# A change to a kernel

A Trainium2 kernel in raw Bass. Each change is traced through the code before it is run; then its result is given, and at the end why.

## The inputs

From the reference program:

~~~python
D_MODEL = 1024
BATCH = 1
SEQ = 512
DEPTH = 2
CHUNK = 64
Q_BLOCK = 128
A_WIDTH = D_MODEL // 2
A_HEADS = 4
A_DK = A_WIDTH // A_HEADS
A_DV = A_WIDTH // A_HEADS
B_WIDTH = D_MODEL - A_WIDTH
B_HEADS = 4
B_HEAD_DIM = B_WIDTH // (2 * B_HEADS)
EVEN_IN = 4 * A_WIDTH + 3 * B_WIDTH
C_HEADS = 16
C_HEAD_DIM = D_MODEL // C_HEADS
ODD_IN = 4 * D_MODEL + C_HEADS
D_FF = -(-8 * D_MODEL // (3 * 256)) * 256
N_EVEN = (DEPTH + 1) // 2
N_ODD = DEPTH // 2
ALPHA = (2 * DEPTH) ** 0.25
BETA = (8 * DEPTH) ** -0.25
MASK_VALUE = -1e30
kernel_name = "hybrid_hgrn2_diffattn_fox_deepnorm"
F32 = jnp.float32
_drawn_inputs = setup_inputs
def setup_inputs(seed: int = 0) -> dict:
    key = jax.random.key(seed)
    ks = jax.random.split(key, 21)
    nrm = lambda k, shape, s: jax.random.normal(k, shape, F32) * s
    d_in = D_MODEL ** -0.5
    return {
        "x": nrm(ks[0], (BATCH, SEQ, D_MODEL), 1.0),
        "even_w_in": nrm(ks[1], (N_EVEN, D_MODEL, EVEN_IN), d_in),
        "even_w_out": nrm(ks[2], (N_EVEN, D_MODEL, D_MODEL), d_in * BETA),
        "hgrn_lb_logits": nrm(ks[3], (N_EVEN, A_WIDTH), 0.1),
        "diff_lq1": nrm(ks[4], (N_EVEN, B_HEAD_DIM), 0.1),
        "diff_lk1": nrm(ks[5], (N_EVEN, B_HEAD_DIM), 0.1),
        "diff_lq2": nrm(ks[6], (N_EVEN, B_HEAD_DIM), 0.1),
        "diff_lk2": nrm(ks[7], (N_EVEN, B_HEAD_DIM), 0.1),
        "hgrn_norm_g": 1.0 + nrm(ks[8], (N_EVEN, A_DV), 0.02),
        "diff_norm_g": 1.0 + nrm(ks[9], (N_EVEN, 2 * B_HEAD_DIM), 0.02),
        "fox_w_in": nrm(ks[10], (N_ODD, D_MODEL, ODD_IN), d_in),
        "fox_w_out": nrm(ks[11], (N_ODD, D_MODEL, D_MODEL), d_in * BETA),
        "fox_b_f": 2.0 + nrm(ks[12], (N_ODD, C_HEADS), 0.1),
        "fox_qnorm_g": 1.0 + nrm(ks[13], (N_ODD, C_HEAD_DIM), 0.02),
        "fox_knorm_g": 1.0 + nrm(ks[14], (N_ODD, C_HEAD_DIM), 0.02),
        "ffn_w1": nrm(ks[15], (DEPTH, D_MODEL, 2 * D_FF), d_in),
        "ffn_w2": nrm(ks[16], (DEPTH, D_FF, D_MODEL), D_FF ** -0.5 * BETA),
        "ln1_g": 1.0 + nrm(ks[17], (DEPTH, D_MODEL), 0.02),
        "ln1_b": nrm(ks[18], (DEPTH, D_MODEL), 0.02),
        "ln2_g": 1.0 + nrm(ks[19], (DEPTH, D_MODEL), 0.02),
        "ln2_b": nrm(ks[20], (DEPTH, D_MODEL), 0.02),
    }
def setup_inputs(seed=0):
    import zlib
    import numpy as np
    out = dict(_drawn_inputs(seed))
    spreads = {}
    factors = {'diff_lq1': 3.054,
     'diff_lk1': 8.0,
     'diff_lq2': 8.0,
     'diff_lk2': 3.491,
     'hgrn_norm_g': 8.0,
     'diff_norm_g': 8.0,
     'fox_b_f': 64.0,
     'fox_qnorm_g': 8.0,
     'fox_knorm_g': 8.0}
    for name, (base, spread) in spreads.items():
        noise = np.random.default_rng([zlib.crc32(name.encode()), seed]).standard_normal(out[name].shape)
        drawn = base * np.exp(spread * noise) if base else spread * noise
        out[name] = __import__('jax').numpy.asarray(drawn.astype(out[name].dtype))
    for name, factor in factors.items():
        out[name] = (out[name] * factor).astype(out[name].dtype)
    return out
~~~

## The kernel

This version passes the check below. Parts that the changes do not touch are left out, as marked.

~~~python
import math
from contextlib import ExitStack
import concourse.bass as bass
from concourse import mybir
F32 = mybir.dt.float32
F32R = mybir.dt.float32r
BF16 = mybir.dt.bfloat16
U16 = mybir.dt.uint16
ALU = mybir.AluOpType
ACT = mybir.ActivationFunctionType
AX_X = mybir.AxisListType.X
P = 128
D = 1024
TS = 512
NT = TS // P
KD = D // P
DEPTH = 2
AH = 4
FH = 16
HD = 64
CHUNK = 64
HA = HD + 2
D_FF = 2816
NF = D_FF // P
ALPHA = (2 * DEPTH) ** 0.25
LAM_INIT = 0.8 - 0.6 * math.exp(-0.3 * 0)
LEVELS = [64, 32, 16, 8, 4, 2, 1]
SLOT = 2048
RAW = 2
RING = 3
PIECES = 4
FOX_ORDER = [("q", 0), ("k", 0), ("v", 0), ("q", 1), ("k", 1), ("v", 1), ("q", 2), ("k", 2),
             ("q", 3), ("k", 3), ("g", 0), ("g", 1)]
FOX_FIRST = 3
QUARTER = 4 * NT
TINY = 2.0 ** -64
LN_EXP = "natural_log_exp_and_others"
def weight_chunks(w):
    out = []
    def feature_major(stage, m, n0):
        out.append((stage, [(0, m[:, n0:n0 + 256].rearrange("(k p) n -> p k n", p=P), KD, 256)], KD * 256))
    def token_major(stage, m, n0, k0, nk, width=512):
        src = m[k0 * P:(k0 + nk) * P, n0:n0 + width].rearrange("(k p) n -> p k n", p=P)
        out.append((stage, [(0, src, nk, width)], nk * width))
    def columns(stage, m, n0):
        token_major(stage, m, n0, 0, 4)
        token_major(stage, m, n0, 4, 4)
    def tail(l, mixer_out):
        for half in range(2):
            columns(f"out{l}", mixer_out, half * 512)
        for j in range(NF):
            w1 = w["ffn_w1"][l].rearrange("(k p) n -> p k n", p=P)
            out.append((f"up{l}", [(0, w1[:, :, j * P:(j + 1) * P], KD, P),
                                   (KD * P, w1[:, :, D_FF + j * P:D_FF + (j + 1) * P], KD, P)], SLOT))
        for half in range(2):
            k0 = 0
            for nk in [2, 4, 4, 4, 4, 4]:
                token_major(f"down{l}", w["ffn_w2"][l], half * 512, k0, nk)
                k0 += nk
# ... lines 60 to 80 left out
def build(nc, w, out):
    chunks = weight_chunks(w)
# ... lines 83 to 85 left out
    with ExitStack() as ctx:
        top = [-(-nc.sbuf_base // 32) * 32]
        def at(name, shape, dt, offset):
            return nc.alloc_sbuf_tensor_at(name, shape, dt, offset=offset)
        def place(name, free, dt, size):
            t = at(name, [P, *free], dt, top[0])
            n = size
            for f in free:
                n *= f
            top[0] += -(-n // 32) * 32
            return t
        x_res = place("x_res", [NT, D], F32, 4)
# ... lines 98 to 102 left out
        ident = place("ident", [P], F32, 4)
# ... lines 104 to 112 left out
        def take(name, free, dt, at_el):
            t = at(name, [P, *free], dt, arena + 4 * at_el)
            n = 1
            for f in free:
                n *= f
            return t, at_el + n
# ... lines 119 to 153 left out
        assert e <= 2 * NF * TS, e
        top[0] = arena + 2 * NF * TS * 4
        assert top[0] <= nc.sbuf_top, (top[0], nc.sbuf_top)
        banks = ctx.enter_context(nc.psum_tensor("banks", [P, 8, 512], F32))
        psum = [banks[:, b, :] for b in range(8)]
        def sem(name):
            return ctx.enter_context(nc.semaphore(name))
        w_loaded = [sem(f"w_loaded{i}") for i in range(RAW)]
        hi_ready, lo_ready, w_used = sem("hi_ready"), sem("lo_ready"), sem("w_used")
        consts_in, x_in, out_done = sem("consts_in"), sem("x_in"), sem("out_done")
        lam_in = sem("lam_in")
        bank_full = [sem(f"bank{b}_full") for b in range(8)]
        freed = {"act": [sem(f"bank{b}_read_act") for b in range(8)],
                 "dve": [sem(f"bank{b}_read_dve") for b in range(8)]}
        act_step, dve_step = sem("act_step"), sem("dve_step")
        T_hi, T_lo = sem("T_hi"), sem("T_lo")
        S = {}
        def named(*names):
            for n in names:
                S[n] = sem(n)
        named("norm_done", "o_ready", "var_ready", "root_ready", "silu_done", "h_hi", "h_lo", "h_mul",
              "arena_free", "sig_done", "q_done", "gate_done", "i_done", "bq_done", "bk_done", "bv_done",
# ... lines 176 to 178 left out
              "f_arg", "f_exp", "f_ln", "logf_done", "c_done", "sq_done", "qvar", "qroot", "qn_done", "qn_used",
              "qA_done", "v_done", "g_done", "act_free", "fmax", "fexp", "fturn", "fpT", "fpv", "ffin")
        chunk_used = {}
        PAIR = {(t, t): t for t in range(NT)} | {(0, 1): 4, (1, 2): 5, (2, 3): 6, (0, 2): 7, (1, 3): 8, (0, 3): 9}
        uses, bank_count, last = {}, [0] * 8, [None] * 8
        read_count = {"act": [0] * 8, "dve": [0] * 8}
        rows = [w[n][l:l + 1, :] for l in range(DEPTH) for n in ("ln1_g", "ln1_b", "ln2_g", "ln2_b")]
        n_masks = 2 + len(LEVELS)
        masks_f32 = bkT[:, :, :].rearrange("p h n -> p (h n)")[:, 0:n_masks * P].rearrange("p (m n) -> p m n", n=P)
        consts = [(ident[:, :], w["c_ident"]), (masks_f32, w["c_masks"]),
                  (gains[:, 0:1], w["hgrn_norm_g"].rearrange("o d -> d o")),
                  (gains[:, 1:2], w["diff_norm_g"].rearrange("o d -> d o")),
                  (gains[0:HD, 4:5], w["fox_qnorm_g"].rearrange("o d -> d o")),
                  (gains[0:HD, 5:6], w["fox_knorm_g"].rearrange("o d -> d o")),
                  (gains[0:FH, 6:7], w["fox_b_f"].rearrange("o d -> d o")),
                  (gains[HD:P, 4:6], w["c_ones"][HD:P, :]), (gains[0:FH, 2:4], w["c_ones"][0:FH, :]),
                  ]
        consts += [(gains[:, 8 + h:9 + h], w["hgrn_lb_logits"][:, h * P:(h + 1) * P].rearrange("o d -> d o"))
                   for h in range(AH)]
        consts += [(ln_rows[i:i + 1, :], row) for i, row in enumerate(rows)]
        lam_loads = [(spans, w["c_spans"])]
        lam_loads += [(lam_rows[:, i * HD:(i + 1) * HD], w[n][0:1, :].to_broadcast([P, HD]))
                     for i, n in enumerate(("diff_lq1", "diff_lk1", "diff_lq2", "diff_lk2"))]
        N_CONSTS = len(consts)
        block = ctx.enter_context(nc.Block())
        def chunk_at(stage, i=0):
            return stage_chunks[stage][i]
        def hi(c, a, n):
            return w_hi[c % RING][:, a:a + n]
        def lo(c, a, n):
            return w_lo[c % RING][:, a:a + n]
# ... lines 210 to 234 left out
        D_UNITS = AH * NT
        gate_pieces = [(c, p) for c in stage_chunks["a_g"] for p in range(PIECES)]
        GATE_AT = len(gate_pieces) + 1
        ROOT_LAG = 2
        fox_pieces = [(c, p) for name, i in FOX_ORDER for c in stage_chunks[f"fox{name}{i}"] for p in range(PIECES)]
        n_first = PIECES * sum(len(stage_chunks[f"fox{name}{i}"]) for name, i in FOX_ORDER[:FOX_FIRST])
        fox_slots = [(piece, None) for piece in fox_pieces[:n_first]]
        F_UNITS = 4 * QUARTER
        share = (len(fox_pieces) - n_first) // 4
        for j in range(4):
            between = fox_pieces[n_first + j * share:n_first + (j + 1) * share]
            for i in range(QUARTER):
                a, b = (min(n * share // (QUARTER - 2), share) for n in (i, i + 1))
                fox_slots.append((between[a] if b > a else None, QUARTER * j + i))
        fox_slots += [(None, F_UNITS + i) for i in range(3)]
        GATE0_AT = 3 * QUARTER + 10
        def heads_at(i):
            if not 0 <= i < len(fox_slots) or fox_slots[i][0] is None:
                return None
            c, p = fox_slots[i][0]
            stage = chunks[c][0]
            if stage[3] not in "qk":
                return None
            part, j = "qk".index(stage[3]), int(stage[4])
            return part, j, p, (2 * j + part) * NT + p
        def group_at(i):
            if not 0 <= i < len(fox_slots) or fox_slots[i][0] is None:
                return None
            c, p = fox_slots[i][0]
            stage = chunks[c][0]
            return (stage, p) if stage[3] in "vg" and stage_chunks[stage][1] == c else None
        def nth(kinds, u):
            return sum(1 for k, _, _ in units[:u] if k in kinds)
        MM = ("diag", "level", "kdec", "kdec2")
        EXP = ("level", "qdec", "kdec")
        DEC = ("level", "qdec", "kdec", "kdec2")
        def groups_of(c):
            stage = chunks[c][0]
            i = stage_chunks[stage].index(c)
            if stage in ("a_f", "a_q", "b_q", "b_k"):
                return [(stage, 2 * i), (stage, 2 * i + 1)]
            if i % 2 == 1:
                return [(stage, t) for t in range(NT)]
            return []
        def dec_buf(n):
            return o_even[:, 2 + n % 2, 512:D]
        def lf_buf(h):
            return o_even[:, h, 512:D]
        def exp_buf(n):
            return o_even[:, n % 2, 512:D]
        def halves(ap, b):
            return ap.rearrange("p (n two b) -> p n two b", two=2, b=b)
        def fox_gate(half, t):
            return v_all[:, t, 0:512] if half == 0 else qA[:, 0, t, :]
        def silu_buf(j):
            return silu_g[:, j, :]
        def h_buf(j):
            return psum[4 + j % 2]
        @block.tensor
        def _(pe):
            mm = nc.tensor.matmul
            def open_bank(key, bank, reader):
                if last[bank]:
                    who, count = last[bank]
                    pe.wait_ge(freed[who][bank], count)
                read_count[reader][bank] += 1
                bank_count[bank] += 1
                last[bank] = (reader, read_count[reader][bank])
                uses[key] = (bank, bank_count[bank], reader)
                return psum[bank]
            def close_bank(key, ins):
                ins.then_inc(bank_full[uses[key][0]], 1)
            def used_with_bank(c, key):
                chunk_used[c] = (bank_full[uses[key][0]], uses[key][1])
            alone = [0]
            def used_alone(c, ins):
                ins.then_inc(w_used, 1)
                alone[0] += 1
                chunk_used[c] = (w_used, alone[0])
            gid = [0]
            def next_gemm_bank():
                gid[0] += 1
                return (gid[0] - 1) % 4
            def products(acc, l_hi, l_lo, r_hi, r_lo, first, final):
                mm(acc, l_hi, r_lo, start=first, stop=False)
                mm(acc, l_lo, r_hi, start=False, stop=False)
                return mm(acc, l_hi, r_hi, start=False, stop=final)
            def weights_in(c):
                pe.wait_ge(hi_ready, c + 1)
                pe.wait_ge(lo_ready, c + 1)
# ... lines 325 to 364 left out
            def columns(stage, reader, src_hi=xT_hi, src_lo=xT_lo):
                a, b = stage_chunks[stage]
                yield from token_chunk(a, reader, src_hi, src_lo, 0, True, False)
                yield from token_chunk(b, reader, src_hi, src_lo, 4, False, True)
            def drain(pieces):
                for _ in pieces:
                    pass
            turns = [0]
            def turn_tile(tag, t, src, ready, first_bank):
                for r in range(2):
                    if r == 0:
                        ready()
                    key = (tag, t, r)
                    acc = open_bank(key, first_bank + r, "dve")
                    for j in range(4):
                        f = (4 * r + j) * P
                        ins = nc.tensor.transpose(acc[:, j * P:(j + 1) * P], src[:, t, f:f + P], ident[:, :])
                    close_bank(key, ins)
            def wait_tiles(n):
                pe.wait_ge(T_hi, 2 * n)
                pe.wait_ge(T_lo, 2 * n)
            pe.wait_ge(consts_in, 16 * N_CONSTS)
            for t in range(NT):
                turn_tile("x", t, x_res, lambda: pe.wait_ge(x_in, 16), 2 * t)
            turned_tiles = [NT]
            def norm_tail(tag, step, src_tiles):
                for t in range(NT + 2):
                    if t < NT:
                        src_tiles(t)
                    if t >= 2:
                        n = step * NT + t - 1
                        turn_tile(tag, t - 2, x_res, lambda: pe.wait_ge(S["norm_done"], n), (0, 0, 2, 4)[t - 2])
                turned_tiles[0] += NT
            def mixer_out(l):
                o = o_even if l == 0 else o_fox
                for t in range(NT):
                    turn_tile(f"o{l}", t, o, lambda: pe.wait_ge(S["o_ready"], l * NT + t + 1), 2 * (t % 2))
                turned_tiles[0] += NT
                wait_tiles(turned_tiles[0])
                a, b, c2, d2 = stage_chunks[f"out{l}"]
                drain(token_chunk(a, "dve", xT_hi, xT_lo, 0, True, False))
                drain(token_chunk(b, "dve", xT_hi, xT_lo, 4, False, (f"out{l}", 0)))
                tail_products((f"out{l}", 1), [(c2, 0), (d2, 4)], xT_hi, xT_lo, f"n1_{l}", 2 * l)
            def tail_products(name, parts, src_hi, src_lo, tag, step, acc_open=False):
                def tile(t):
# ... lines 410 to 415 left out
                    for n, (c, k0) in enumerate(parts):
                        if t == 0:
                            weights_in(c)
                        nk = chunks[c][2] // 512
                        for k in range(nk):
                            ins = products(acc, src_hi[:, k0 + k, tok], src_lo[:, k0 + k, tok],
# ... lines 422 to 435 left out
            def swiglu(l):
                wait_tiles(turned_tiles[0])
                for j, c in enumerate(stage_chunks[f"up{l}"]):
                    weights_in(c)
                    for part in range(2):
                        key = (f"up{l}", j, part)
                        acc = open_bank(key, next_gemm_bank(), "act" if part == 0 else "dve")
                        for k in range(KD):
                            a = part * KD * P + k * P
                            ins = products(acc[:, :], hi(c, a, P), lo(c, a, P), xT_hi[:, k, :],
                                           xT_lo[:, k, :], k == 0, k == KD - 1)
                        close_bank(key, ins)
                    used_with_bank(c, key)
                cs = stage_chunks[f"down{l}"]
                pe.wait_ge(S["h_lo"], (l + 1) * NF)
                spread_rows(2 * l + 1)
                k0 = 0
                for i in range(6):
                    drain(token_chunk(cs[i], "dve", hT_hi, hT_lo, k0, i == 0, (f"down{l}", 0) if i == 5 else False))
                    k0 += chunks[cs[i]][2] // 512
                k0 = 0
                for i in range(6, 9):
                    drain(token_chunk(cs[i], "dve", hT_hi, hT_lo, k0, i == 6, False))
                    k0 += chunks[cs[i]][2] // 512
                parts = []
                for i in range(9, 12):
                    parts.append((cs[i], k0))
                    k0 += chunks[cs[i]][2] // 512
                tail_products((f"down{l}", 1), parts, hT_hi, hT_lo, f"n2_{l}", 2 * l + 1, acc_open=True)
            def spread_rows(n):
                for i in range(4):
                    key = ("rows", n, i)
                    acc = open_bank(key, 4 + i, "dve")
                    row = 2 * n + i // 2
                    sel = ident[0:8, row:row + 1].to_broadcast([8, P])
                    close_bank(key, mm(acc[:, :], sel, ln_rows[0:8, (i % 2) * 512:(i % 2) * 512 + 512],
                                       start=True, stop=True))
# ... lines 473 to 475 left out
            def turn_ln(h):
                acc = open_bank(("turn", h), 4 + h, "act")
                pe.wait_ge(S["lf_done"], h + 1)
                for t in range(NT):
                    ins = nc.tensor.transpose(acc[:, t * P:(t + 1) * P], lf_buf(h)[:, t * P:(t + 1) * P], ident[:, :])
                close_bank(("turn", h), ins)
            def decay_sums(u):
                if u >= len(units) or units[u][0] not in EXP:
                    return
                kind, h, n = units[u]
                acc = open_bank(("arg", u), 6, "act")
                pe.wait_ge(S["lfT_done"], h + 1)
                m = {"level": n, "qdec": len(LEVELS), "kdec": len(LEVELS) + 1}[kind]
                for t in range(NT):
                    ins = mm(acc[:, t * P:(t + 1) * P], lfT[:, h, t * P:(t + 1) * P], spans[:, m, :],
                             start=True, stop=True)
                close_bank(("arg", u), ins)
# ... lines 493 to 529 left out
            pieces = {}
            for kind, a, b in even_seq:
                if kind == "unit":
                    unit_products(a)
                    continue
                if kind == "turn":
                    turn_ln(a)
                    continue
                if kind == "lead":
                    pe.wait_ge(lam_in, 16 * len(lam_loads))
                    pe.wait_ge(S["q_done"], 1)
                    decay_sums(0)
                    decay_sums(1)
                    continue
                stage = chunks[a][0]
                if stage not in pieces:
                    if stage in ("a_i", "b_v"):
                        pieces[stage] = columns(stage, "act")
                    else:
# ... lines 549 to 556 left out
            N = D_UNITS
            gen = columns("a_g", "act")
            for s in range(N + 3):
# ... lines 560 to 573 left out
                if 2 <= s < N + 2:
# ... lines 575 to 578 left out
                    for j in range(i + 1):
                        ins = nc.tensor.transpose(acc[:, j * P:(j + 1) * P], p_map[:, u % 3, 0, j * P:(j + 1) * P],
                                                  ident[:, :])
                    close_bank(("pT", u), ins)
                if s >= 3:
# ... lines 584 to 602 left out
            used_with_bank(c, "fox_f")
            def turn_heads(part, j, t, n):
                pe.wait_ge(S["qn_done"], n + 1)
                key = ("heads", n)
                acc = open_bank(key, 7, "act")
                for i in range(4):
                    ins = nc.tensor.transpose(acc[0:HA, i * P:(i + 1) * P], qn[:, n % 2, i, :], ident[:, :])
                close_bank(key, ins)
            def gates():
                acc = open_bank("cum", 6, "dve")
                pe.wait_ge(S["logf_done"], 1)
                for t in range(NT):
                    ins = nc.tensor.transpose(acc[:, t * FH:(t + 1) * FH], gate_T[0:FH, 0, t * P:(t + 1) * P],
                                              ident[0:FH, 0:FH])
                close_bank("cum", ins)
            running = {}
            for i, (piece, s) in enumerate(fox_slots):
                if piece:
                    stage = chunks[piece[0]][0]
                    if stage not in running:
                        if stage[3] in "qk":
                            running[stage] = token_chunk(piece[0], "dve", xT_hi, xT_lo, 0, True, True, 256)
                        else:
                            running[stage] = columns(stage, "act")
                    next(running[stage])
                if i == 1:
                    gates()
                if heads_at(i - 2):
                    turn_heads(*heads_at(i - 2))
                if s is None:
                    continue
                if s < F_UNITS:
                    h, i = s // NT, s % NT
                    n = (i + 1) * P
                    j = s // QUARTER
                    if s % QUARTER == 0:
                        pe.wait_ge(S["qA_done"], 2 * NT * (j + 1))
                        pe.wait_ge(S["v_done"], NT * (j // 2 + 1))
                    acc = open_bank(("fs", s), 7 if s > 3 * QUARTER and s % 2 else 4, "act")
                    mm(acc[:, 0:n], qA[0:HA, j % 2, h % 4, i * P:(i + 1) * P], kA[0:HA, j % 2, h % 4, 0:n],
                       start=True, stop=False)
                    close_bank(("fs", s), mm(acc[:, n - P:n], ident_bf[:, :], fox_mask[:, :], start=False, stop=True))
                if 2 <= s < F_UNITS + 2:
# ... lines 646 to 649 left out
                    for j in range(i + 1):
                        ins = nc.tensor.transpose(acc[:, j * P:(j + 1) * P], p_fox[:, u % 3, j * P:(j + 1) * P],
                                                  ident[:, :])
                    close_bank(("fT", u), ins)
                if s >= 3:
# ... lines 655 to 660 left out
                                 start=j == 0, stop=j == i)
                    close_bank(("fv", u), ins)
            for gen in running.values():
                drain(gen)
            spread_rows(2)
            mixer_out(1)
            swiglu(1)
        @block.sync
        def _(sp):
            sp.dma_start(x_res[:, :, :], w["x"][0].rearrange("(t p) d -> p t d", p=P)).then_inc(x_in, 16)
            def load(c):
                if c >= RAW:
                    sp.wait_ge(lo_ready, c - RAW + 1)
                for off, src, a, b in chunks[c][1]:
                    dst = w_raw[c % RAW][:, off:off + a * b].rearrange("p (a b) -> p a b", a=a)
                    sp.dma_start(dst, src).then_inc(w_loaded[c % RAW], 16)
            load(0)
            for dst, src in consts:
                sp.dma_start(dst, src).then_inc(consts_in, 16)
            for dst, src in lam_loads:
                sp.dma_start(dst, src).then_inc(lam_in, 16)
            for c in range(1, len(chunks)):
                load(c)
            o = out[0].rearrange("(t p) d -> p t d", p=P)
            for t in range(NT):
                sp.wait_ge(S["norm_done"], 3 * NT + t + 1)
                sp.dma_start(o[:, t, :], x_res[:, t, :]).then_inc(out_done, 16)
            sp.wait_ge(out_done, 16 * NT)
        @block.gpsimd
        def _(pool):
            for c, (_, _, size) in enumerate(chunks):
                pool.wait_ge(hi_ready, c + 1)
                if c >= RING:
                    pool.wait_ge(*chunk_used[c - RING])
                for a in range(0, size, 1024):
                    n = min(1024, size - a)
                    ins = nc.gpsimd.tensor_tensor(w_lo[c % RING][:, a:a + n], w_raw[c % RAW][:, a:a + n],
                                                  w_hi[c % RING][:, a:a + n].bitcast(F32), ALU.subtract)
                ins.then_inc(lo_ready, 1)
        def reader_of(eng, counts):
            def full(key):
                bank, n, _ = uses[key]
                eng.wait_ge(bank_full[bank], n)
                return psum[bank]
            def chain(ins, s):
                ins.then_inc(s, 1)
                counts[id(s)] = counts.get(id(s), 0) + 1
                eng.wait_ge(s, counts[id(s)])
            return full, chain
        @block.scalar
        def _(act):
            counts = {}
            full, chain = reader_of(act, counts)
            step = lambda ins: chain(ins, act_step)
            release = lambda ins, key: chain(ins, freed["act"][uses[key][0]])
            fn = nc.scalar.activation
            rounded = [0]
            loaded = {0: 0, 1: 0}
            need = []
            for c, (_, loads, _) in enumerate(chunks):
                loaded[c % RAW] += 16 * len(loads)
                need.append(loaded[c % RAW])
            def hi_upto(n):
                while rounded[0] < min(n, len(chunks)):
                    c = rounded[0]
                    act.wait_ge(w_loaded[c % RAW], need[c])
                    if c >= RING:
                        act.wait_ge(*chunk_used[c - RING])
                    size = chunks[c][2]
                    chain(fn(w_hi[c % RING][:, 0:size], w_raw[c % RAW][:, 0:size], ACT.Copy), hi_ready)
                    rounded[0] += 1
            def split_hi(tag, t):
                for r in range(2):
                    acc = full((tag, t, r))
                    dst = xT_hi[:, 4 * r:4 * r + 4, t * P:(t + 1) * P]
                    src = acc[:, :].rearrange("p (k n) -> p k n", k=4)
                    if tag == "o0":
                        chain(fn(dst, src, ACT.Copy, scale=gains[:, r:r + 1]), T_hi)
                    else:
                        chain(fn(dst, src, ACT.Copy), T_hi)
            roots = [0]
            def root(dst, src, arg_sem, n, done):
                act.wait_ge(arg_sem, n)
                step(fn(dst, src, ACT.Ln))
                chain(fn(dst, dst, ACT.Exp, scale=-0.5), done)
            def evac(key, dst, src_fn, func=ACT.Copy):
                acc = full(key)
                release(fn(dst, src_fn(acc), func), key)
            whole = lambda acc: acc[:, :]
            hi_upto(2)
            act.wait_ge(S["lam_arg"], 1)
            chain(fn(small[:, 0:2], small[:, 0:2], ACT.Exp), S["lam_exp"])
            chain(fn(small[:, 16:20], small[:, 16:20], ACT.Exp), S["lam_exp"])
            for t in range(NT):
                split_hi("x", t)
                hi_upto(3)
            def projected(stage, dst, func):
                for h in range(AH):
                    hi_upto(stage_chunks[stage][h // 2] + 3)
                    evac((stage, h), dst[:, h, :], whole, func)
            projected("a_f", kT, ACT.Sigmoid)
            act.sem_inc(S["sig_done"], 1)
            nc.scalar.preload_act_table_set("natural_log")
            for h in range(AH):
                act.wait_ge(S["ln_arg"], h + 1)
                step(fn(q_dec[:, :], q_dec[:, :], ACT.Ln))
                chain(fn(k_dec[:, :], k_dec[:, :], ACT.Ln), S["ln_done"])
                if h == 1:
                    hi_upto(stage_chunks["a_q"][0] + 3)
            projected("a_q", qT, ACT.Silu)
            act.sem_inc(S["q_done"], 1)
            nc.scalar.preload_act_table_set(LN_EXP)
            def decay(u):
                if u >= len(units) or units[u][0] not in EXP:
                    return
                acc = full(("arg", u))
                x = nth(EXP, u)
                if x >= 2:
                    act.wait_ge(S["dec_done"], nth(DEC, u) - 1)
                release(fn(exp_buf(x), acc[:, :], ACT.Exp), ("arg", u))
                act.sem_inc(S["e_done"], 1)
# ... lines 782 to 824 left out
            N = D_UNITS
# ... lines 826 to 869 left out
            def mixer_tail(l):
                for t in range(NT):
                    split_hi(f"o{l}", t)
                hi_upto(stage_chunks[f"out{l}"][0] + 3)
                hi_upto(stage_chunks[f"out{l}"][2] + 2)
                hi_upto(stage_chunks[f"up{l}"][0] + 1)
                norm_act(f"n1_{l}", 2 * l, stage_chunks[f"up{l}"][0])
# ... lines 877 to 911 left out
            for i, (piece, s) in enumerate(fox_slots):
# ... lines 913 to 916 left out
                if group_at(i - 1):
# ... lines 918 to 922 left out
                    elif t == NT - 1:
# ... lines 924 to 927 left out
                        nc.scalar.preload_act_table_set(LN_EXP)
                if heads_at(i - 1):
                    part, j, t, n = heads_at(i - 1)
                    acc = full((f"fox{'qk'[part]}{j}", t))
                    if n >= 2:
                        act.wait_ge(S["qvar"], n - 1)
                    chain(fn(sq[:, n % 2, :], acc[:, 0:256], ACT.Square), S["sq_done"])
                if s is not None and s < F_UNITS:
# ... lines 936 to 945 left out
                    act.sem_inc(S["fexp"], 1)
                if heads_at(i - 1):
                    part, j, t, n = heads_at(i - 1)
                    root(fox_ms[:, n % 2, 1, :], fox_ms[:, n % 2, 0, :], S["qvar"], n + 1, S["qroot"])
                if s is not None and 2 <= s < F_UNITS + 2:
                    u = s - 2
                    n = (u % NT + 1) * P
                    key = ("fT", u)
                    acc = full(key)
                    if u >= 2:
                        full(("fv", u - 2))
                    release(fn(pT_fox[:, u % 2, 0:n], acc[:, 0:n], ACT.Copy), key)
                    act.sem_inc(S["fpT"], 1)
                if heads_at(i - 2):
                    part, j, t, n = heads_at(i - 2)
                    acc = full(("heads", n))
                    dst = (qA, kA)[part][0:HA, j % 2, :, t * P:(t + 1) * P]
                    src = acc[0:HA, :].rearrange("p (k n) -> p k n", k=4)
                    release(fn(dst, src, ACT.Copy, scale=gains[0:HA, 4 + part:5 + part]), ("heads", n))
                    act.sem_inc(S["qA_done"], 1)
            hi_upto(stage_chunks["out1"][0] + 2)
            mixer_tail(1)
            swiglu_act(1)
        @block.vector
        def _(dve):
            counts = {}
            full, chain = reader_of(dve, counts)
            step = lambda ins: chain(ins, dve_step)
            release = lambda ins, key: chain(ins, freed["dve"][uses[key][0]])
            v = nc.vector
            tt, ts, stt = v.tensor_tensor, v.tensor_scalar, v.scalar_tensor_tensor
            split = [0]
            def split_lo(tag, t):
                for r in range(2):
                    split[0] += 1
                    acc = full((tag, t, r))
                    dve.wait_ge(T_hi, split[0])
                    tok = slice(t * P, (t + 1) * P)
                    dst = xT_lo[:, 4 * r:4 * r + 4, tok]
                    high = xT_hi[:, 4 * r:4 * r + 4, tok].bitcast(F32)
                    src = acc[:, :].rearrange("p (k n) -> p k n", k=4)
                    if tag == "o0":
                        ins = stt(dst, src, gains[:, r:r + 1], high, ALU.mult, ALU.subtract)
                    else:
                        ins = tt(dst, src, high, ALU.subtract)
                    release(ins, (tag, t, r))
                    dve.sem_inc(T_lo, 1)
            def free_now(key):
                s = freed["dve"][uses[key][0]]
                counts[id(s)] = counts.get(id(s), 0) + 1
                dve.sem_inc(s, 1)
            def refine(r, var, tmp):
                step(tt(tmp, r, r, ALU.mult))
                step(tt(tmp, tmp, var, ALU.mult))
                step(ts(tmp, tmp, -0.5, 1.5, ALU.mult, ALU.add))
                step(tt(r, r, tmp, ALU.mult))
            dve.wait_ge(consts_in, 16 * N_CONSTS)
            dve.wait_ge(lam_in, 16 * len(lam_loads))
            step(v.tensor_copy(ident_bf[:, :], ident[:, :]))
            step(v.tensor_copy(fox_mask[:, :], masks_f32[:, 0, :]))
            step(v.tensor_copy(diff_mask[:, :], masks_f32[:, 1, :]))
            step(v.tensor_copy(level_mask[:, :, :], masks_f32[:, 2:n_masks, :]))
            lam4 = lam_rows.rearrange("p (a b) -> p a b", a=4)
            for m in range(2):
                dots = bv[:, 3, (4 + m) * HD:(5 + m) * HD]
                step(tt(dots, lam4[:, 2 * m, :], lam4[:, 2 * m + 1, :], ALU.mult))
                step(v.tensor_reduce(small[:, m:m + 1], dots, AX_X, ALU.add))
            lg = gains[:, 8:12]
            step(tt(small[:, 16:20], lg, lg, ALU.subtract))
            step(ts(gains[:, 1:2], gains[:, 1:2], 1.0 - LAM_INIT, None, ALU.mult))
            step(ts(gains[0:HD, 4:5], gains[0:HD, 4:5], HD ** -0.5, None, ALU.mult))
            dve.sem_inc(S["lam_arg"], 1)
            for t in range(NT):
                split_lo("x", t)
            dve.wait_ge(S["lam_exp"], 2)
            step(tt(small[:, 2:3], small[:, 1:2], small[:, 0:1], ALU.subtract))
            step(ts(small[:, 2:3], small[:, 2:3], -LAM_INIT, None, ALU.add))
            step(v.reciprocal(small[:, 20:24], small[:, 16:20]))
            step(tt(small[:, 16:20], small[:, 16:20], small[:, 20:24], ALU.mult))
            step(tt(small[:, 8:12], small[:, 16:20], small[:, 16:20], ALU.subtract))
            step(ts(small[:, 12:16], small[:, 8:12], -1.0, 1.0, ALU.mult, ALU.add))
            dve.wait_ge(S["sig_done"], 1)
            for h in range(AH):
                k = kT[:, h, :]
                step(ts(k, k, small[:, 12 + h:13 + h], small[:, 8 + h:9 + h], ALU.mult, ALU.add))
                step(ts(q_dec[:, :], k, TINY, None, ALU.max))
                step(ts(k_dec[:, :], k, 1.0 / TINY, 1.0, ALU.mult, ALU.min))
                chain(ts(k, k, -1.0, 1.0, ALU.mult, ALU.add), S["ln_arg"])
                dve.wait_ge(S["ln_done"], h + 1)
# ... lines 1035 to 1065 left out
            def merge(u):
# ... lines 1067 to 1083 left out
                if kind == "value":
                    norm_var(h, 0)
            def norm_var(h, part):
                dve.wait_ge(S["ms_done"], h + 1 if part == 0 else AH + NT * (h + 1))
                chain(ts(stats[:, :, 4 + h], stats[:, :, h], 1.0 / P, 1e-6, ALU.mult, ALU.add), S["var_ready"])
            def norm_head(h, part):
                dve.wait_ge(S["root_ready"], part * AH + h + 1)
                r = stats[:, :, 8 + h]
                refine(r, stats[:, :, 4 + h], stats[:, :, 12])
# ... lines 1093 to 1101 left out
            U = len(units)
# ... lines 1103 to 1110 left out
            N = D_UNITS
# ... lines 1112 to 1148 left out
            def add_left(key, t, half):
                xs = x_res[:, t, half * 512:(half + 1) * 512]
                release(stt(xs, xs, ALPHA, full(key)[:, :], ALU.mult, ALU.add), key)
                step(v.bn_stats(stats[:, t, 6 * half:6 * half + 6], xs))
# ... lines 1153 to 1175 left out
            def mixer_tail(l):
                for t in range(NT):
                    split_lo(f"o{l}", t)
                for t in range(NT):
                    add_left((f"out{l}", 0, t), t, 0)
                norm(f"n1_{l}", (f"out{l}",), 2 * l)
# ... lines 1182 to 1195 left out
            def lo_h(l, j):
                dve.wait_ge(S["h_hi"], l * NF + j + 1)
                chain(tt(hT_lo[:, j, :], h_buf(j), hT_hi[:, j, :].bitcast(F32), ALU.subtract), S["h_lo"])
# ... lines 1199 to 1201 left out
            release(ts(z, full("fox_f")[0:FH, :], gains[0:FH, 6:7], None, ALU.add), "fox_f")
            chain(stt(e, z, -1.0, z, ALU.mult, ALU.min), S["f_arg"])
            step(ts(z, z, 0.0, None, ALU.min))
            dve.wait_ge(S["f_ln"], 1)
            chain(v.tensor_tensor_scan(z, z, e, 0.0, ALU.add, ALU.subtract), S["logf_done"])
            step(v.memset(qn[:, :, :, HD:HA], 1.0))
            def square_sums(part, j, t, n):
                dve.wait_ge(S["sq_done"], n + 1)
                m = fox_ms[:, n % 2, :, :]
                step(v.tensor_reduce(m[:, 0, :], sq[:, n % 2, :].rearrange("p (h d) -> p h d", h=4), AX_X, ALU.add))
                chain(ts(m[:, 0, :], m[:, 0, :], 1.0 / HD, 1e-6, ALU.mult, ALU.add), S["qvar"])
            def fox_heads(part, j, t, n):
                key = (f"fox{'qk'[part]}{j}", t)
                m = fox_ms[:, n % 2, :, :]
                dve.wait_ge(S["qroot"], n + 1)
                refine(m[:, 1, :], m[:, 0, :], m[:, 2, :])
                if n >= 2:
                    full(("heads", n - 2))
                q = qn[:, n % 2, :, :]
                release(tt(q[:, :, 0:HD], full(key)[:, 0:256].rearrange("p (h d) -> p h d", h=4),
                           m[:, 1, :].unsqueeze(2).to_broadcast([P, 4, HD]), ALU.mult), key)
                if n == 0:
                    sums = full("cum")[:, 0:NT * FH].rearrange("p (t h) -> p t h", t=NT)
                    step(v.tensor_copy(cum[:, 0, :, :], sums))
                    release(ts(cum[:, 1, :, :], sums, -1.0, None, ALU.mult), "cum")
                hs = slice(4 * j, 4 * j + 4)
                step(v.tensor_copy(q[:, :, HD + part], cum[:, part, t, hs]))
                chain(v.memset(q[:, :, HD + 1 - part], 1.0), S["qn_done"])
            def gate_fox(half, t, done):
                dve.wait_ge(S["g_done"], half + 1)
                o = o_fox[:, t, half * 512:(half + 1) * 512]
                chain(tt(o, o, fox_gate(half, t), ALU.mult), done)
            for i, (piece, s) in enumerate(fox_slots):
                if heads_at(i - 1):
                    square_sums(*heads_at(i - 1))
                if s is not None and s < F_UNITS:
                    n = (s % NT + 1) * P
                    c = 32 + s % 4
                    if s >= 4:
                        dve.wait_ge(S["fexp"], s - 3)
                    chain(v.tensor_reduce(small[:, c:c + 1], full(("fs", s))[:, 0:n], AX_X, ALU.max, negate=True),
                          S["fmax"])
                if heads_at(i - 1):
                    fox_heads(*heads_at(i - 1))
                if s is not None and s >= 3:
                    u = s - 3
                    h, i = u // NT, u % NT
                    key = ("fv", u)
                    acc = full(key)
                    step(v.reciprocal(small[:, 40:41], small[:, 36 + u % 4:37 + u % 4]))
                    o = o_fox[:, i, h * HD:(h + 1) * HD]
                    release(ts(o, acc[:, 0:HD], small[:, 40:41], None, ALU.mult), key)
                    dve.sem_inc(S["ffin"], 1)
# ... lines 1255 to 1260 left out
_INS = ["x", "even_w_in", "even_w_out", "hgrn_lb_logits", "diff_lq1", "diff_lk1", "diff_lq2", "diff_lk2",
        "hgrn_norm_g", "diff_norm_g", "fox_w_in", "fox_w_out", "fox_b_f", "fox_qnorm_g", "fox_knorm_g",
        "ffn_w1", "ffn_w2", "ln1_g", "ln1_b", "ln2_g", "ln2_b"]
def _constants():
# ... lines 1265 to 1279 left out
    return {
        "c_ident": np.eye(P, dtype=np.float32),
        "c_masks": masks,
        "c_spans": spans,
        "c_ones": np.ones((P, 2), np.float32),
    }
def kernel(**inputs):
# ... lines 1287 to 1292 left out
    for name, a in [(n, inputs[n]) for n in _INS] + list(_constants().items()):
        a = _np.ascontiguousarray(a)
        arrays[f"in_{name}_dram"] = a
        args[name] = nc.dram_tensor(f"in_{name}_dram", a.shape, _mybir.dt.from_np(a.dtype),
                                    kind="ExternalInput").ap()
    out = nc.dram_tensor("out_0_dram", (1, TS, D), F32, kind="ExternalOutput").ap()
# ... lines 1299 to 1302 left out
~~~

## The check

Each version is built for the chip and then run in the instruction-level simulator with its race detector on. The run must end, and the outputs must be finite and agree with the reference within bounds. A version can fail by a data race, a semaphore race, a deadlock, NaN or inf, wrong values, a read of memory that it has not written, or a refusal by the build. The simulator fills memory that was never written with NaN and refuses most reads of bytes that still belong to an earlier tile.

## Change 1, to the kernel above

~~~diff
--- before.py
+++ after.py
@@ -160,8 +160,9 @@
             return ctx.enter_context(nc.semaphore(name))
         w_loaded = [sem(f"w_loaded{i}") for i in range(RAW)]
         hi_ready, lo_ready, w_used = sem("hi_ready"), sem("lo_ready"), sem("w_used")
-        consts_in, x_in, out_done = sem("consts_in"), sem("x_in"), sem("out_done")
-        lam_in = sem("lam_in")
+        consts_in, out_done = sem("consts_in"), sem("out_done")
+        x_in = [sem(f"x{t}_in") for t in range(NT)]
+        lam_in, ident_in = sem("lam_in"), sem("ident_in")
         bank_full = [sem(f"bank{b}_full") for b in range(8)]
         freed = {"act": [sem(f"bank{b}_read_act") for b in range(8)],
                  "dve": [sem(f"bank{b}_read_dve") for b in range(8)]}
@@ -185,7 +186,7 @@
         rows = [w[n][l:l + 1, :] for l in range(DEPTH) for n in ("ln1_g", "ln1_b", "ln2_g", "ln2_b")]
         n_masks = 2 + len(LEVELS)
         masks_f32 = bkT[:, :, :].rearrange("p h n -> p (h n)")[:, 0:n_masks * P].rearrange("p (m n) -> p m n", n=P)
-        consts = [(ident[:, :], w["c_ident"]), (masks_f32, w["c_masks"]),
+        consts = [(masks_f32, w["c_masks"]),
                   (gains[:, 0:1], w["hgrn_norm_g"].rearrange("o d -> d o")),
                   (gains[:, 1:2], w["diff_norm_g"].rearrange("o d -> d o")),
                   (gains[0:HD, 4:5], w["fox_qnorm_g"].rearrange("o d -> d o")),
@@ -244,7 +245,7 @@
         for j in range(4):
             between = fox_pieces[n_first + j * share:n_first + (j + 1) * share]
             for i in range(QUARTER):
-                a, b = (min(n * share // (QUARTER - 2), share) for n in (i, i + 1))
+                a, b = (min(n * share // (QUARTER - 3), share) for n in (i, i + 1))
                 fox_slots.append((between[a] if b > a else None, QUARTER * j + i))
         fox_slots += [(None, F_UNITS + i) for i in range(3)]
         GATE0_AT = 3 * QUARTER + 10
@@ -383,9 +384,9 @@
             def wait_tiles(n):
                 pe.wait_ge(T_hi, 2 * n)
                 pe.wait_ge(T_lo, 2 * n)
-            pe.wait_ge(consts_in, 16 * N_CONSTS)
+            pe.wait_ge(ident_in, 16)
             for t in range(NT):
-                turn_tile("x", t, x_res, lambda: pe.wait_ge(x_in, 16), 2 * t)
+                turn_tile("x", t, x_res, lambda: pe.wait_ge(x_in[t], 16), 2 * t)
             turned_tiles = [NT]
             def norm_tail(tag, step, src_tiles):
                 for t in range(NT + 2):
@@ -536,6 +537,7 @@
                     turn_ln(a)
                     continue
                 if kind == "lead":
+                    pe.wait_ge(consts_in, 16 * N_CONSTS)
                     pe.wait_ge(lam_in, 16 * len(lam_loads))
                     pe.wait_ge(S["q_done"], 1)
                     decay_sums(0)
@@ -627,8 +629,8 @@
                     next(running[stage])
                 if i == 1:
                     gates()
-                if heads_at(i - 2):
-                    turn_heads(*heads_at(i - 2))
+                if heads_at(i - 3):
+                    turn_heads(*heads_at(i - 3))
                 if s is None:
                     continue
                 if s < F_UNITS:
@@ -667,19 +669,24 @@
             swiglu(1)
         @block.sync
         def _(sp):
-            sp.dma_start(x_res[:, :, :], w["x"][0].rearrange("(t p) d -> p t d", p=P)).then_inc(x_in, 16)
             def load(c):
                 if c >= RAW:
                     sp.wait_ge(lo_ready, c - RAW + 1)
                 for off, src, a, b in chunks[c][1]:
                     dst = w_raw[c % RAW][:, off:off + a * b].rearrange("p (a b) -> p a b", a=a)
                     sp.dma_start(dst, src).then_inc(w_loaded[c % RAW], 16)
-            load(0)
+            sp.dma_start(ident[:, :], w["c_ident"]).then_inc(ident_in, 16)
+            x = w["x"][0].rearrange("(t p) d -> p t d", p=P)
+            for t in range(NT):
+                sp.dma_start(x_res[:, t, :], x[:, t, :]).then_inc(x_in[t], 16)
+                if t == 0:
+                    load(0)
+            load(1)
             for dst, src in consts:
                 sp.dma_start(dst, src).then_inc(consts_in, 16)
             for dst, src in lam_loads:
                 sp.dma_start(dst, src).then_inc(lam_in, 16)
-            for c in range(1, len(chunks)):
+            for c in range(2, len(chunks)):
                 load(c)
             o = out[0].rearrange("(t p) d -> p t d", p=P)
             for t in range(NT):
@@ -747,13 +754,13 @@
                 acc = full(key)
                 release(fn(dst, src_fn(acc), func), key)
             whole = lambda acc: acc[:, :]
-            hi_upto(2)
+            hi_upto(1)
+            for t in range(NT):
+                split_hi("x", t)
+            hi_upto(3)
             act.wait_ge(S["lam_arg"], 1)
             chain(fn(small[:, 0:2], small[:, 0:2], ACT.Exp), S["lam_exp"])
             chain(fn(small[:, 16:20], small[:, 16:20], ACT.Exp), S["lam_exp"])
-            for t in range(NT):
-                split_hi("x", t)
-                hi_upto(3)
             def projected(stage, dst, func):
                 for h in range(AH):
                     hi_upto(stage_chunks[stage][h // 2] + 3)
@@ -956,8 +963,8 @@
                         full(("fv", u - 2))
                     release(fn(pT_fox[:, u % 2, 0:n], acc[:, 0:n], ACT.Copy), key)
                     act.sem_inc(S["fpT"], 1)
-                if heads_at(i - 2):
-                    part, j, t, n = heads_at(i - 2)
+                if heads_at(i - 3):
+                    part, j, t, n = heads_at(i - 3)
                     acc = full(("heads", n))
                     dst = (qA, kA)[part][0:HA, j % 2, :, t * P:(t + 1) * P]
                     src = acc[0:HA, :].rearrange("p (k n) -> p k n", k=4)
@@ -999,6 +1006,9 @@
                 step(tt(tmp, tmp, var, ALU.mult))
                 step(ts(tmp, tmp, -0.5, 1.5, ALU.mult, ALU.add))
                 step(tt(r, r, tmp, ALU.mult))
+            for t in range(NT):
+                split_lo("x", t)
+            dve.wait_ge(ident_in, 16)
             dve.wait_ge(consts_in, 16 * N_CONSTS)
             dve.wait_ge(lam_in, 16 * len(lam_loads))
             step(v.tensor_copy(ident_bf[:, :], ident[:, :]))
@@ -1015,8 +1025,6 @@
             step(ts(gains[:, 1:2], gains[:, 1:2], 1.0 - LAM_INIT, None, ALU.mult))
             step(ts(gains[0:HD, 4:5], gains[0:HD, 4:5], HD ** -0.5, None, ALU.mult))
             dve.sem_inc(S["lam_arg"], 1)
-            for t in range(NT):
-                split_lo("x", t)
             dve.wait_ge(S["lam_exp"], 2)
             step(tt(small[:, 2:3], small[:, 1:2], small[:, 0:1], ALU.subtract))
             step(ts(small[:, 2:3], small[:, 2:3], -LAM_INIT, None, ALU.add))
@@ -1232,6 +1240,8 @@
                 o = o_fox[:, t, half * 512:(half + 1) * 512]
                 chain(tt(o, o, fox_gate(half, t), ALU.mult), done)
             for i, (piece, s) in enumerate(fox_slots):
+                if heads_at(i - 2):
+                    fox_heads(*heads_at(i - 2))
                 if heads_at(i - 1):
                     square_sums(*heads_at(i - 1))
                 if s is not None and s < F_UNITS:
@@ -1241,8 +1251,6 @@
                         dve.wait_ge(S["fexp"], s - 3)
                     chain(v.tensor_reduce(small[:, c:c + 1], full(("fs", s))[:, 0:n], AX_X, ALU.max, negate=True),
                           S["fmax"])
-                if heads_at(i - 1):
-                    fox_heads(*heads_at(i - 1))
                 if s is not None and s >= 3:
                     u = s - 3
                     h, i = u // NT, u % NT
~~~

### Trace

1. Hunks in order.
   - Semaphores: `x_in` becomes four, `x{t}_in`, and `ident_in` is new.
   - `consts` loses the `ident` entry.
   - `fox_slots` spacing goes from `QUARTER - 2` to `QUARTER - 3`.
   - PE: the opening wait is on `ident_in`, each x tile waits `x_in[t]`, and the `consts_in` wait moves to "lead".
   - PE: `turn_heads` lag goes from 2 to 3 (bank 7, `qn`).
   - SP: order is ident, x tile 0, chunk 0, x tiles 1–3, chunk 1, consts, lam, then chunks 2 and up.
   - ACT: `hi_upto(1)`, all `split_hi`, `hi_upto(3)`, then the lam exponentials.
   - ACT: the `qA`/`kA` copy lag goes from 2 to 3.
   - DVE: `split_lo` moves ahead of the constant work.
   - DVE: `fox_heads` moves to the top of the iteration with lag 2.

2. Constants at PE. Which constants does PE read before "lead"? `turn_tile` reads `x_res[:, t]` and `ident`. `pe.wait_ge(ident_in, 16)` and `x_in[t]` cover both. The lambda is called inside `turn_tile` on the same trip, so `t` is the current one (0, 1, 2, 3). The weight products shown read only `xT` and weights; `token_chunk` and `feature_chunk` are left out. `spans` is read in `decay_sums`, after the `lam_in` wait. `ln_rows` is read in `spread_rows`, after "lead". `ident_in`, `x_in[t]` and `consts_in` are waited at their full totals: 16, 16, and `16 * N_CONSTS`, with `N_CONSTS = len(consts)` following the removal. The Trainium skill's DMA page says only the full increment means that the data landed, and the waits use exactly that.

3. Does DVE read anything early? `split_lo("x", t)` takes the `else` branch, with no `gains`. It reads the bank after `full` and `xT_hi` after `T_hi >= split[0]`. Then `ident_in`, `consts_in` and `lam_in` are all waited before `ident_bf`, the masks and `lam_rows` are touched. Closed by those three waits.

4. Start-up cycle? ACT `hi_upto(1)` needs `w_loaded[0] = need[0]`, from `load(0)`, which has no wait. `split_hi` needs only PE's transposes in banks 0–7. `hi_upto(3)` needs chunk 1 (`load(1)`, no wait) and chunk 2. `load(2)` waits `lo_ready >= 1`; pool gives that after `hi_ready >= 1`, already raised. RING is 3, so chunks 0–2 need no `chunk_used`. SP reaches `load(2)` after consts and lam, which wait on nothing. ACT then waits `lam_arg`; DVE raises it after `split_lo`, which needs `T_hi` up to 8, already issued by ACT. DVE waits `lam_exp >= 2` only after that. No cycle.

5. New overlap: formerly PE waited `consts_in` before the x transposes, and ACT's `split_hi` followed `lam_arg`. Now xT writes run beside the constant DMAs. Could `masks_f32` or `lam_rows` share bytes with xT? `masks_f32` is a view of `bkT`, an output of the b_k projection, whose source is xT, so both must be live together. `dots` uses `bv[:, 3, 4*HD:6*HD]`, and bv is likewise a projection output. The allocation of `lam_rows` is left out, though the `dots` offset starts just where four 64-wide rows would end. `spans` is read by the units interleaved with projections. The printed lines show no shared bytes. Overwrites of `bkT` and `bv` by ACT come after `lam_arg`, which follows the copies and dots on DVE.

6. Bank reuse after x. Banks 0–7 carry reader "dve", count 1. The first GEMM bank 0 waits `freed["dve"][0]`, which `split_lo` raises after `T_hi` shows that ACT has finished reading. ACT and DVE are ordered on each bank. Closed.

7. `x_res` itself: DVE first rewrites it in `add_left`, after PE's product banks. PE had waited all four `x_in[t]` before then, so the order passes through the bank semaphores.

8. Slots. Taking q/k as one chunk and v/g as two, as `columns` and the schedule require, there are 64 pieces, `n_first` = 16, `share` = 48/4 = 12. With divisor 13, `n*12//13` steps at i = 1 through 12 (i=0: 0→0; i=1: 0→1; i=12: 11→12). No piece is lost: the minimum caps at 12 and n=13 reaches 12. Old trips were 1–6 and 8–13.

9. Does the longer lag miss `qA_done`? Quarter 0 starts at index 16: the last k0 piece is index 7, copied at 10, count 8. Quarter 1 (index 32): k1 ends at 16+8 = 24, copied at 27, count 16. Quarter 2 (index 48): k2 is the last third of quarter 1's 12 pieces, ending at 32+12 = 44, turned and copied at 47, count 24. That is the tight one, and it lands one slot before `pe.wait_ge(S["qA_done"], 24)` at 48. With the old divisor and lag 3 it would have been 45+3 = 48, so the divisor change is what pays. Quarter 3: k3 ends at 56, copied at 59, before 64. Closed.

10. Two-deep buffers with the new lags, head n at slot i.
   - `sq[n%2]`: Square(n) at i+1 waits `qvar >= n-1`, so the sums of n-2 are done.
   - `fox_ms[n%2]`: `square_sums(n)` is at DVE i+1. `fox_heads(n-2)` is at or before i, earlier in DVE's order and chained by `step`. ACT's `root(n)` writes after `qvar >= n+1`, hence after `fox_heads(n-2)` has read. `fox_heads(n)` waits `qroot >= n+1`.
   - `qn[n%2]`: `fox_heads(n)` waits `full(("heads", n-2))`; PE turned n-2 at or before slot i+1, DVE writes at i+2.
   All close by waits, not by schedule.

11. Cycle inside the fox loop? At PE slot i, `turn_heads(i-3)` waits `qn_done` from the top of DVE iteration i-1. That waits `qroot` from ACT iteration i-2, whose root waits `square_sums` in DVE iteration i-2. Every edge goes to an earlier slot. Within one slot, ACT Square → DVE sums → DVE `fmax` → ACT exp → ACT root: DVE raises `qvar` before `fmax`, and ACT raises `sq_done` before waiting `fmax`. The exp and transpose-product bodies are partly left out but unchanged.

12. PSUM. A q/k product bank (0–3) is reopened four GEMM pieces later, at slot i+4; DVE releases it at i+2. ACT's Square on it precedes `qroot`, so the release comes after both readers. Example: k3's last piece is at quarter trip 8, released at 10, reopened by g0 at 12. Bank 7: `turn_heads` waits ACT's copy of the previous head, done in an earlier iteration. Scores take bank 7 only for s > 48, and the last head is turned at 59, that is s = 43.

13. `cum`: `gates()` opens bank 6 at slot 1. `fox_heads` with n = 0 now runs at DVE iteration 2 and waits `full("cum")`. It still precedes the `cum` reads in the same call. Negative indices in `heads_at(i-3)` return None.

14. Buffer halves: q2/k2 go into `qA`/`kA` half 0 during quarter 1, which reads half 1. The ACT copy follows PE transposes issued after quarter 0's scores; the Trainium skill's TensorE page says matmuls complete in program order. The gate in `qA[:, 0]` belongs to quarter 3, whose scores read half 1. g0's second chunk stays at trips 1–4, so `GATE0_AT` still follows it.

15. Weighing: no fault has been found. The riskiest new access is the k2 copy into `kA` at slot 47 before quarter 2's first score, closed by `pe.wait_ge(S["qA_done"], 2 * NT * (j + 1))`. The remaining doubt is the left-out placement of `lam_rows`. The forecast is a pass.

Verdict before the run: it passes the check (chance of passing: 88 in 100).

### Result

The version passed the check.

## Why change 1 passed

A near version failed with a semaphore race:

~~~text
SemaphoreRace: PE (I-104) waits for semaphore $106 x_in >= 16, which can be met by SP (I-8003) (incremented it to 16) and also by SP (I-8007) (incremented it to 64): on hardware the wait may pass after either.
~~~

From that version to this one:

~~~diff
--- before.py
+++ after.py
@@ -161,5 +161,6 @@
         w_loaded = [sem(f"w_loaded{i}") for i in range(RAW)]
         hi_ready, lo_ready, w_used = sem("hi_ready"), sem("lo_ready"), sem("w_used")
-        consts_in, x_in, out_done = sem("consts_in"), sem("x_in"), sem("out_done")
+        consts_in, out_done = sem("consts_in"), sem("out_done")
+        x_in = [sem(f"x{t}_in") for t in range(NT)]
         lam_in, ident_in = sem("lam_in"), sem("ident_in")
         bank_full = [sem(f"bank{b}_full") for b in range(8)]
@@ -386,5 +387,5 @@
             pe.wait_ge(ident_in, 16)
             for t in range(NT):
-                turn_tile("x", t, x_res, lambda: pe.wait_ge(x_in, 16 * (t + 1)), 2 * t)
+                turn_tile("x", t, x_res, lambda: pe.wait_ge(x_in[t], 16), 2 * t)
             turned_tiles = [NT]
             def norm_tail(tag, step, src_tiles):
@@ -678,5 +679,5 @@
             x = w["x"][0].rearrange("(t p) d -> p t d", p=P)
             for t in range(NT):
-                sp.dma_start(x_res[:, t, :], x[:, t, :]).then_inc(x_in, 16)
+                sp.dma_start(x_res[:, t, :], x[:, t, :]).then_inc(x_in[t], 16)
                 if t == 0:
                     load(0)
~~~

The change splits one load of `x_res` into four DMAs, and PE transposes each tile as it lands, so the riskiest place is the count PE waits on for tile t. This version gives each tile its own semaphore: `x_in = [sem(f"x{t}_in") for t in range(NT)]`, with `.then_inc(x_in[t], 16)` and `pe.wait_ge(x_in[t], 16)`. Only one DMA feeds each semaphore, and 16 is its full total.

The near version kept one `x_in` for all four DMAs and waited for `16 * (t + 1)`. The message says PE's wait for `x_in >= 16` can be met by I-8003 (incremented to 16) or by I-8007 (incremented to 64); these are likely the loads of tiles 0 and 3.

The rule comes from the message and from the Trainium skill's DMA page: a DMA's engines finish independently, so increments from later DMAs sharing a semaphore can fill an earlier count before that data has landed. On a chip the transpose could then read a stale part of tile 0 (not run).

`consts_in` is also shared by many DMAs, but it is waited for only at `16 * N_CONSTS`, the sum of them all.

The trace in hindsight. The forecast was right. Step 2 decided it: each `x_in[t]` is waited at its full total, with the correct `t` in the lambda. It did not spell out that these four loads on one semaphore, waited for one by one, would race.

Step 11 says "Every edge goes to an earlier slot", but ACT's `root` waits for `qvar` from `square_sums` of the same slot, since both use `heads_at(i - 1)`. Its next sentence treats that case correctly.

Step 5 rested on the left-out placement of `lam_rows`. Step 8 rested on the chunk list, and step 12 on `token_chunk`, both left out in part or whole. Step 12's "at slot i+4" is only the tightest case: k2's last piece is at slot 44, and four pieces later is q3's last, at slot 52, which leaves more room. The pass settles the `lam_rows` doubt for the simulator. Step 9's count with the old divisor, 45+3 = 48, recounts correctly but was not run.

To carry over. When one load is split into several DMAs whose consumer waits for them one by one, check that each has its own semaphore, or that a shared one is waited for only at the sum of all its DMAs, or that each increment a wait does not count is ordered after that wait or after the increments it counts.
